# A change to a kernel

A Trainium2 kernel in Tile. Each change is traced through the code before it is run; then its result is given, and at the end why.

## The inputs

From the reference program:

~~~python
D_MODEL = 1024
BATCH = 1
SEQ = 512
DEPTH = 1
N_HEADS = 8
HEAD_DIM = 64
N_KV_GROUPS = 2
HEADS_PER_GROUP = N_HEADS // N_KV_GROUPS
ATTN_WIDTH = N_HEADS * HEAD_DIM
KV_WIDTH = N_KV_GROUPS * HEAD_DIM
CMP_BLOCK = 32
CMP_STRIDE = 16
CMP_HIDDEN = 128
SEL_BLOCK = 64
SEL_TOP = 16
WINDOW = 512
Q_CHUNK = 64
FORCE_BONUS = 1.0e4
NEG_INF = -1.0e30
CONV_CH = 512
CONV_WIDTH = 31
FFN_DIM = 2816
FFN_CONV_WIDTH = 3
NORM_EPS = 1e-6
IN_SIZES = (ATTN_WIDTH, KV_WIDTH, KV_WIDTH, KV_WIDTH, KV_WIDTH, KV_WIDTH, KV_WIDTH,
            3 * N_HEADS, 2 * CONV_CH, 2 * D_MODEL)
N_IN = sum(IN_SIZES)
DEPTH_2 = 2
GRID_W = 64
Q_BLOCK = 128
EPS = 1e-6
ROPE_THETA = 10000.0
A_HEADS = 8
A_KV_HEADS = 2
A_GROUPS = A_HEADS // A_KV_HEADS
A_Q = A_HEADS * HEAD_DIM
A_KV = A_KV_HEADS * HEAD_DIM
A_OUT = A_Q
B_HEADS = 8
B_NOPE = 64
B_ROPE = 32
B_V = 64
B_Q_LORA = 256
B_KV_LORA = 128
B_OUT = B_HEADS * B_V
C_HEADS = 16
C_KV_HEADS = 4
C_GROUPS = C_HEADS // C_KV_HEADS
WINDOW_2 = 128
def setup_inputs(seed=0):
    out = dict(first_inputs(seed))
    for name, value in second_inputs(seed + 1).items():
        if name != "x":
            out[name + "_2"] = value
    return out
def setup_inputs(seed=0):
    import zlib
    import numpy as np
    out = dict(_drawn_inputs(seed))
    spreads = {}
    factors = {'cmp_pe_k': 8.0,
     'cmp_pe_v': 2.926,
     'conv_dw_b': 3.756,
     'conv_ln_g': 2.813,
     'conv_ln_b': 7.92,
     'ffn_dw_b': 4.115,
     'norm_w_2': 8.0,
     'ada_b_2': 4.52,
     'a_q_norm_2': 8.0,
     'a_k_norm_2': 8.0,
     'b_q_lora_norm_2': 8.0,
     'b_kv_lora_norm_2': 8.0,
     'b_w_uq_2': 3.18,
     'b_w_uk_2': 3.374,
     'c_sink_2': 8.0,
     'final_norm_2': 2.842}
    for name, (base, spread) in spreads.items():
        noise = np.random.default_rng([zlib.crc32(name.encode()), seed]).standard_normal(out[name].shape)
        drawn = base * np.exp(spread * noise) if base else spread * noise
        out[name] = __import__('jax').numpy.asarray(drawn.astype(out[name].dtype))
    for name, factor in factors.items():
        out[name] = (out[name] * factor).astype(out[name].dtype)
    return out
~~~

## The kernel

This version passes the check below. Parts that the changes do not touch are left out, as marked.

~~~python
from contextlib import ExitStack
import numpy as np
import concourse.bacc as bacc
import concourse.bass as bass
import concourse.tile as tile
from concourse import mybir
from concourse.bass_utils import run_bass_kernel_spmd
F32 = mybir.dt.float32
F32R = mybir.dt.float32r
I32 = mybir.dt.int32
AF = mybir.ActivationFunctionType
OP = mybir.AluOpType
AX = mybir.AxisListType
S = 512
D = 1024
KT = D // 128
FFN = 2816
FT = FFN // 128
EPS = 1e-6
BIG = 1e30
VEC = {}
for _name, _n in (("g1", 8), ("g2", 8), ("fg", 8), ("fn", 8), ("c", 8), ("nw", 16), ("adab", 48),
                  ("cw", 124), ("cb", 4), ("lng", 4), ("lnb", 4), ("fw", 132), ("fb", 44),
                  ("cqg", 2), ("ckvg", 1), ("pek", 16), ("pev", 16)):
    VEC[_name] = (sum(n for _, n in VEC.values()), _n)
NVEC = sum(n for _, n in VEC.values())
CST = []
# ... lines 28 to 34 left out
NCST = [sum(n for _, n in d.values()) for d in CST]
def build(ctx, tc, I, out):
    nc = tc.nc
    PE, A, V, G = nc.tensor, nc.scalar, nc.vector, nc.gpsimd
    count = [0]
    pools = {}
    PSUM = bass.MemoryType.PSUM
    def pool(name, bufs, space=None):
        p = tc.tile_pool(name=name, bufs=bufs) if space is None else tc.tile_pool(name=name, bufs=bufs, space=space)
        pools[name] = ctx.enter_context(p)
    for name, bufs in (("k", 1), ("x", 8), ("h", 47), ("m", 8), ("p", 10), ("t", 6), ("wr", 2), ("wh", 4),
                       ("wl", 4), ("b", 2), ("r", 1), ("s", 8), ("z", 4)):
        pool(name, bufs)
    for name, bufs in (("pg", 2), ("ps", 3), ("pt", 2), ("po", 1)):
        pool(name, bufs, PSUM)
    def new(p, shape=(128, 512), dt=F32, tag=None):
        count[0] += 1
        return pools[p].tile(list(shape), dt, tag=tag or p, name=f"{p}{count[0]}")
    def f(ap):
        return ap.bitcast(F32)
# ... lines 55 to 57 left out
    X = [new("x") for _ in range(KT)]
    nc.sync.dma_start(X[0], I["xT"][0:128, :])
    nc.sync.dma_start(vec, I["vec"])
    def cv(name, i=0, n=1):
        o = VEC[name][0] + i
        return vec[:, o:o + n]
    def cc(name, i=0, n=None):
        for t, d in zip(cst, CST):
            if name in d:
                o, m = d[name]
                return t[:, o + i:o + i + (m if n is None else n)]
    def load_constants(z):
        cst[z] = new("k", (128, max(NCST[1:])), tag="cstz")
        nc.sync.dma_start(cst[z][:, 0:NCST[z]], I[f"cst{z}"])
    ident = cc("ident")
    ones = new("k", (128, 128), tag="ones")
    V.memset(ones, 1.0)
    wpools = [[("t", "wh", "wl", G), ("t", "wh", "wl", V), ("wr", "wh", "wl", G)]]
    wcount = [0]
    def wload(src, kt, n, p=None, lo_engine=None):
        wcount[0] += 1
        pr, ph, pl, eng = wpools[0][wcount[0] % len(wpools[0])]
        if p:
            ph, pl = p
        raw = new(pr, (128, 512))
        hi = new(ph, (128, 512), F32R)
        lo = new(pl, (128, 512), F32R)
        z = kt * n
        nc.sync.dma_start(raw[:, :z], src.rearrange("p k n -> p (k n)"))
        A.activation(hi[:, :z], raw[:, :z], AF.Copy)
        (lo_engine or eng).tensor_sub(lo[:, :z], raw[:, :z], f(hi[:, :z]))
        return [(hi[:, i * n:(i + 1) * n], lo[:, i * n:(i + 1) * n]) for i in range(kt)]
    def wsplit(src, kt, n, p=None, lo_engine=None):
        w = []
        step = max(1, 512 // n)
        for k in range(0, kt, step):
            w += wload(src[:, k:min(kt, k + step), :], min(kt, k + step) - k, n, p, lo_engine)
        return w
    def mm3(ps, ls, rs, start=True, stop=True):
        n = len(ls)
        for i, ((lh, ll), (rh, rl)) in enumerate(zip(ls, rs)):
            PE.matmul(ps, ll, rh, start=start and i == 0, stop=False)
            PE.matmul(ps, lh, rl, start=False, stop=False)
            PE.matmul(ps, lh, rh, start=False, stop=stop and i == n - 1)
    gcount = [0]
    def gemm_bank():
        return new("pg")
    def wide_bank():
        gcount[0] += 1
        return new(("pg", "ps", "pg", "ps", "ps")[gcount[0] % 5])
    def split(src, scale=None, lo_engine=None, shape=(128, 512), p="h"):
        hi = new(p, shape, F32R)
        lo = new(p, shape, F32R)
        if scale is None:
            A.activation(hi, src, AF.Copy)
            (lo_engine or V).tensor_sub(lo, src, f(hi))
        else:
            A.activation(hi, src, AF.Copy, scale=scale)
            V.scalar_tensor_tensor(lo, src, scale, f(hi), op0=OP.mult, op1=OP.subtract)
        return hi, lo
    def newton(x):
        n = x.shape[1]
        y = new("s", (128, 16))[:, :n]
        t = new("s", (128, 16))[:, :n]
        V.tensor_scalar(y.bitcast(I32), x.bitcast(I32), -0.5, float(0x5F3759DF), op0=OP.mult, op1=OP.add)
        for _ in range(3):
            V.tensor_mul(t, y, y)
            V.scalar_tensor_tensor(t, t, -0.5, x, op0=OP.mult, op1=OP.mult)
            V.scalar_tensor_tensor(y, t, 1.5, y, op0=OP.add, op1=OP.mult)
        return y
    def rsqrt(src, scale, eps):
        x = new("s", (128, 16))[:, :src.shape[1]]
        V.tensor_scalar(x, src, scale, eps, op0=OP.mult, op1=OP.add)
        return newton(x)
    def row_bcast(col, tag="ps"):
        ps = new(tag)
        for i in range(col.shape[1]):
            PE.matmul(ps[:, i * 128:(i + 1) * 128], col[:, i:i + 1].to_broadcast([128, 128]), ident,
                      start=True, stop=True)
        return ps
    def to_sbuf(ps, tag="R"):
        t = new("r", tag=tag)
        V.tensor_copy(t, ps)
        return t
    class Squares:
        def __init__(self, a=0, b=512):
            self.c = slice(a, b)
            self.acc = self.last = None
        def put(self, t):
            if self.acc is None:
                self.acc = t
            else:
                if self.last is not None:
                    if not self.own:
                        t0, self.acc = self.acc, new("z", (128, 542))[:, 0:512]
                        G.tensor_add(self.acc[:, self.c], t0[:, self.c], self.last[:, self.c])
                        self.own = True
                    else:
                        G.tensor_add(self.acc[:, self.c], self.acc[:, self.c], self.last[:, self.c])
                self.last = t
        own = False
        def add(self, src, scale=1.0):
            t = new("p")
            A.activation(t[:, self.c], src[:, self.c], AF.Square, scale=scale)
            self.put(t)
        def sums(self):
            st = new("ps")
            n = 0
            for i in range(self.c.start, self.c.stop, 128):
                PE.matmul(st[:, n:n + 1], self.acc[:, i:i + 128], ones[:, 0:1], start=True, stop=False)
                PE.matmul(st[:, n:n + 1], self.last[:, i:i + 128], ones[:, 0:1], start=False, stop=True)
                n += 1
            return st[:, 0:n]
    def stack_q(src, r0, scale):
        st = new("h", dt=F32R)
        o = 64 - r0
        A.activation(st[r0:r0 + 64], src[r0:r0 + 64], AF.Copy, scale=scale)
        V.scalar_tensor_tensor(st[o:o + 64], src[r0:r0 + 64], scale, f(st[r0:r0 + 64]),
                               op0=OP.mult, op1=OP.subtract)
        return st
    def stack_k(src, r0, n=512, dst=None):
        kh, kl = dst or (new("h", dt=F32R), new("h", dt=F32R))
        o = 64 - r0
        A.activation(kh[r0:r0 + 64, :n], src[r0:r0 + 64, :n], AF.Copy)
        V.tensor_sub(kl[r0:r0 + 64, :n], src[r0:r0 + 64, :n], f(kh[r0:r0 + 64, :n]))
        A.activation(kh[o:o + 64, :n], src[r0:r0 + 64, :n], AF.Copy)
        V.tensor_copy(kl[o:o + 64, :n], f(kl[r0:r0 + 64, :n]))
        return kh, kl
    def stack_v(src, heads, dst):
        s3 = src.rearrange("p (h d) -> p h d", d=64)
        A.activation(dst[:, :, 0:64], s3, AF.Copy)
        V.tensor_sub(dst[:, :, 64:128], s3, f(dst[:, :, 0:64]))
    def transpose_bank(parts):
        ps = new("pt")
        n = 0
        for src, o in parts:
            PE.transpose(ps[:, o:o + 128], src, ident)
            n = max(n, o + 128)
        hi = new("t", dt=F32R)
        lo = new("t", dt=F32R)
        A.activation(hi[:, :n], ps[:, :n], AF.Copy)
        V.tensor_sub(lo[:, :n], ps[:, :n], f(hi[:, :n]))
        return hi, lo
    def pv(o, v, pt, a, b, pa, start, stop):
        for z, t in enumerate(pt):
            PE.matmul(o[:, a:b], v, t[:, pa:pa + b - a], start=start and z == 0, stop=stop and z == 1)
    def o_half(o, head, dst):
        r0 = 64 * (head % 2)
        z = 64 - r0
        t = new("t")
        A.activation(t[r0:r0 + 64], o[z:z + 64], AF.Copy)
        V.tensor_add(dst[r0:r0 + 64], o[r0:r0 + 64], t[r0:r0 + 64])
    xg = []
    w0 = []
    for k in range(KT):
        if k:
            nc.sync.dma_start(X[k], I["xT"][k * 128:(k + 1) * 128, :])
        hi = new("h", dt=F32R)
        lo = new("h", dt=F32R)
        A.activation(hi, X[k], AF.Copy, scale=cv("g1", k))
# ... lines 218 to 232 left out
    R1 = to_sbuf(row_bcast(r1))
    def gemm(src, xs, kt=KT, bank=gemm_bank):
        w = wsplit(src, kt, 128)
        ps = bank()
        mm3(ps, w, xs)
        return ps
    def windows(ps, pe):
        t = new("p")
        V.tensor_mul(t, ps, R1)
        th, tl = split(t, p="p")
        Z = []
# ... lines 244 to 283 left out
        A.activation(hid, hp, AF.Gelu_apprx_tanh, bias=pc)
# ... lines 285 to 289 left out
        return (hh, hl), split(w2r, shape=(128, 64), p="p")
    KB = []
    ZK = windows(pkv[0], cv("pek", 0, 16))
    ZV = windows(pkv[1], cv("pev", 0, 16))
    for b in range(2):
        ps = gemm(I["w_q"][2 + b], xg)
        t = new("p")
        V.tensor_mul(t, ps, R1)
        KB.append([stack_k(t, 0), stack_k(t, 64)])
    def natural(w, xs, n, i, bank=gemm_bank):
        ps = bank()
        mm3(ps[:, 0:n], [(xh[:, i * 128:(i + 1) * 128], xl[:, i * 128:(i + 1) * 128]) for xh, xl in xs], w)
        return ps
    VB = []
    GN = new("k", (128, 4, 24), tag="gates")
    w = wsplit(I["w_v"], KT, 280, ("m", "h"))
    for i in range(4):
        ps = natural(w, xg, 280, i)
# ... lines 308 to 313 left out
    zs, conv = [], []
# ... lines 315 to 329 left out
    def query_pair(m):
        ps = gemm(I["w_q"][4 + m], xg)
        t = new("p")
        V.tensor_mul(t, ps, R1)
        return [stack_q(t, 0, 0.125), stack_q(t, 64, 0.125)]
# ... lines 335 to 355 left out
        V.tensor_reduce(out=mx, in_=p3, op=OP.max, axis=AX.X)
        V.tensor_tensor(p3, p3, mx.unsqueeze(2).to_broadcast([128, 16, 32]), op=OP.subtract)
        A.activation(p, p, AF.Exp)
        V.tensor_reduce(out=sm, in_=p3, op=OP.add, axis=AX.X)
# ... lines 360 to 363 left out
        G.tensor_tensor(p3, p3, sm.unsqueeze(2).to_broadcast([128, 16, 32]), op=OP.mult)
# ... lines 365 to 368 left out
    QG = [query_pair(0)]
# ... lines 370 to 372 left out
    KC = new("k", (128, 2, 2, 32), F32R, "kc")
    k3 = kp[0:64, 0:64].rearrange("p (g n) -> p g n", g=2)
# ... lines 375 to 379 left out
    VC = []
# ... lines 381 to 389 left out
    def b1_scores(h, b, q, bias):
        g = h // 4
        u = [new("p"), new("p"), new("p")]
        P = [u[0][:, 0:128], u[1][:, 0:256], u[0][:, 128:512], u[2][:, 0:512]]
        for i in range(4):
# ... lines 395 to 400 left out
            p = P[i]
            V.tensor_tensor_reduce(out=p, in0=ps[:, :w], in1=bias[:, (3 - i) * 128:512], op0=OP.add, op1=OP.min,
                                   scale=-1.0, scalar=3e38, accum_out=nm[:, 0:1])
            A.activation(p, p, AF.Exp, bias=nm[:, 0:1], scale=-1.0, accum_out=sm[:, 0:1])
            V.reciprocal(sm[:, 1:2], sm[:, 0:1])
            V.tensor_mul(sm[:, 1:2], sm[:, 1:2], GN[:, i, h * 3 + 1 + b:h * 3 + 2 + b])
            G.tensor_scalar(p, p, sm[:, 1:2], 0.0, op0=OP.mult, op1=OP.add)
        return P
    def b1_values(h, b, P, o, pct, dst):
        v = 2 * b + h // 4
        pt = transpose_bank([(P[i][:, 0:128], i * 128) for i in range(4)])
# ... lines 412 to 417 left out
        if b == 1:
            j = 32 * (h % 4)
            for z in range(2):
                PE.matmul(o, VC[h // 4][j:j + 32, 0, :], pct[z][j:j + 32, :], start=False, stop=z == 1)
            o_half(o, h, dst)
    wpools[0] = [("wr", "wh", "wl", G)]
    OF = []
    prev = None
    for h in range(8):
# ... lines 427 to 437 left out
        for b in range(2):
            P = b1_scores(h, b, qs[h % 4], bias)
# ... lines 440 to 445 left out
    OS = [split(t, lo_engine=G) for t in OF]
    def merge_gates(m):
        gts = []
        for b in range(2):
            ps = gemm(I["w_g"][2 * m + b], xg)
            t = new("m" if m < 4 else "h")
            V.tensor_mul(t, ps, R1)
            gts.append(t)
        return gts
    GM = [merge_gates(m) for m in range(8)]
    for t in range(1, 31):
        for c in range(4):
            V.scalar_tensor_tensor(conv[c], zs[c][:, t:t + 512], cv("cw", c * 31 + t), conv[c],
                                   op0=OP.mult, op1=OP.add)
    total = Squares()
    for c in range(4):
        total.put(conv[c])
    mp = new("ps")
    PE.matmul(mp, ones, total.acc, start=True, stop=False)
    PE.matmul(mp, ones, total.last, start=False, stop=True)
    total = Squares()
    for c in range(4):
        V.scalar_tensor_tensor(conv[c], mp, -1.0 / 512, conv[c], op0=OP.mult, op1=OP.add)
        total.add(conv[c])
    RV = to_sbuf(row_bcast(rsqrt(total.sums(), 1.0 / 512, EPS)), "R'")
    ZS = []
    for c in range(4):
        V.tensor_mul(conv[c], conv[c], RV)
        A.activation(conv[c], conv[c], AF.Silu, scale=cv("lng", c), bias=cv("lnb", c))
        ZS.append(split(conv[c], lo_engine=G))
    MG = []
    for m in range(KT):
        gts = GM[m]
        w = wsplit(I["w_br"][m], 8, 128)
        for b, src in enumerate((OS, ZS)):
            A.activation(gts[b], gts[b], AF.Sigmoid)
            ps = wide_bank()
            mm3(ps, w[4 * b:4 * b + 4], src)
            V.tensor_mul(gts[b], ps, gts[b])
        G.tensor_add(gts[0], gts[0], gts[1])
        MG.append(split(gts[0]))
    HG = []
    total = Squares()
    for m in range(KT):
        ps = gemm(I["w_o"][m], MG, bank=wide_bank)
        V.tensor_add(X[m], X[m], ps)
        HG.append(split(X[m], cv("g2", m)))
        total.add(X[m])
    R2 = to_sbuf(row_bcast(rsqrt(total.sums(), 1.0 / D, EPS), "po"), "R'")
    ca = new("k", (128, 8), tag="ca")
    A.activation(ca, cv("c", 0, 8), AF.Silu)
    MD = [new("k", (128, 24), tag=f"md{l}") for l in range(2)]
    def modulation(l, n):
        acc = new("z", (128, 542))[:, 0:512]
        for k in range(KT):
            raw = new("z", (128, 542))[:, 0:512]
            nc.sync.dma_start(raw, I["ada_w"][l, k * 128:(k + 1) * 128, n * 512:(n + 1) * 512])
            if k == 0:
                V.tensor_scalar(acc, raw, ca[:, 0:1], None, op0=OP.mult)
            else:
                V.scalar_tensor_tensor(acc, raw, ca[:, k:k + 1], acc, op0=OP.mult, op1=OP.add)
        mp = new("po")
        for c in range(4):
            PE.matmul(mp[:, c:c + 1], acc[:, c * 128:(c + 1) * 128], ones[:, 0:1], start=True, stop=True)
        V.tensor_add(MD[l][:, 4 * n:4 * n + 4], mp[:, 0:4], cv("adab", 24 * l + 4 * n, 4))
    wpools[0] = [("wr", "wh", "wl", G), ("t", "m", "m", G)]
    for half in range(2):
        ACTV = []
        for j in range(11 * half, 11 * half + 11):
            cs = []
            for b in range(2):
                m = 2 * j + b
# ... lines 518 to 521 left out
                t = new("p")
                A.activation(t, u[:, 0:512], AF.Identity, scale=cv("fw", 3 * m), bias=cv("fb", m))
                for i in (1, 2):
                    V.scalar_tensor_tensor(t, u[:, i:i + 512], cv("fw", 3 * m + i), t, op0=OP.mult, op1=OP.add)
                cs.append(t)
            A.activation(cs[0], cs[0], AF.Silu)
            G.tensor_mul(cs[0], cs[0], cs[1])
            ACTV.append(split(cs[0]))
            if j % 11 < 6:
                modulation(half, j % 11)
        n = 7 if half else 11
        for m in range(KT):
            ps = gemm(I["w_dn"][m][:, 11 * half:11 * half + n, :], ACTV, n, wide_bank)
            V.tensor_add(X[m], X[m], ps)
    wpools[0] = [("wr", "wh", "wl", G)]
    def by_halves(src, k0, k1, xs, evac):
        ws = []
        for th in range(2):
            c = slice(256 * th, 256 * th + 256)
            for m in range(KT):
                if th == 0:
                    ws.append(wsplit(src[m][:, k0:k1, :], k1 - k0, 128, ("h", "h")))
                ps = wide_bank()
                mm3(ps[:, 0:256], ws[m], [(a[:, c], b[:, c]) for a, b in xs])
                evac(th, m, ps[:, 0:256], c)
            yield th, c
    def modulated(k, gain, shift, R, c):
        t = new("p")
        V.scalar_tensor_tensor(t[:, c], X[k][:, c], gain, R, op0=OP.mult, op1=OP.mult)
        if c.start == 0:
            H[k] = (new("h", dt=F32R), new("h", dt=F32R))
        hi, lo = H[k]
        A.activation(hi[:, c], t[:, c], AF.Identity, bias=shift)
        V.scalar_tensor_tensor(lo[:, c], t[:, c], shift, f(hi[:, c]), op0=OP.add, op1=OP.subtract)
    MOD = []
    for l in range(2):
        gn = new("k", (128, 8), tag=f"gnw{l}")
        V.scalar_tensor_tensor(gn, MD[l][:, 8:16], 1.0, cv("nw", 8 * l, 8), op0=OP.add, op1=OP.mult)
        MOD.append((MD[l], gn))
    md, gn = MOD[0]
    fgn = new("k", (128, 8), tag="fgn")
    V.tensor_mul(fgn, gn, cv("fg", 0, 8))
    H = [None] * KT
    sums = [[Squares(256 * th, 256 * th + 256) for _ in range(2)] for th in range(2)]
    def down(th, m, ps, c):
        V.tensor_add(X[m][:, c], X[m][:, c], ps)
        sums[th][0].add(X[m])
        sums[th][1].add(X[m], cv("fg", m))
    for th, c in by_halves(I["w_dn"], 18, 22, ACTV[7:], down):
        v = new("s", (128, 16))[:, 0:4]
        t = new("s", (128, 16))[:, 0:2]
        V.tensor_scalar(v[:, 0:2], sums[th][0].sums(), 1.0 / D, EPS, op0=OP.mult, op1=OP.add)
        V.tensor_scalar(t, v[:, 0:2], EPS, None, op0=OP.mult)
        V.scalar_tensor_tensor(v[:, 2:4], sums[th][1].sums(), 1.0 / D, t, op0=OP.mult, op1=OP.add)
        R = row_bcast(newton(v), "pt")
        for k in range(KT):
            modulated(k, fgn[:, k:k + 1], md[:, k:k + 1], R[:, 256:512], c)
        for k in range(KT):
            V.scalar_tensor_tensor(X[k][:, c], X[k][:, c], cv("fg", k), R[:, 0:256], op0=OP.mult, op1=OP.mult)
    load_constants(2)
    tabs = []
    for name, go in (("q", 0), ("k", 64)):
        for tname in ("axc", "axs"):
            if tname == "axc":
                tab = new("b", (128, 2, 4, 64))
            t = tab[:, 0 if tname == "axc" else 1]
            G.tensor_tensor(t, cc(tname).rearrange("p (i d) -> p i d", d=64),
                            row[:, go:go + 64].unsqueeze(1).to_broadcast([128, 4, 64]), op=OP.mult)
            tabs.append(t)
    tqc, tqs, tkc, tks = tabs
    def rope(dst, src, ctab, stab, heads, d, nb):
        cs = new("p")[:, 0:heads * d].rearrange("p (h d) -> p h d", d=d)
        sn = new("p")[:, 0:heads * d].rearrange("p (h d) -> p h d", d=d)
        V.tensor_tensor(cs, src, ctab.unsqueeze(1).to_broadcast([128, heads, d]), op=OP.mult)
        V.tensor_tensor(sn, src, stab.unsqueeze(1).to_broadcast([128, heads, d]), op=OP.mult)
        for b in range(nb):
            for z in range(2):
                a0 = (2 * b + z) * 16
                b0 = (2 * b + 1 - z) * 16
                V.tensor_tensor(dst[:, :, a0:a0 + 16], cs[:, :, a0:a0 + 16], sn[:, :, b0:b0 + 16], op=OP.add)
    KNT = new("h", (128, 4, 2, 64))
    VA, QN, KN, CN, KR = [], [], [], [], []
    wkv = wsplit(I["w_kv"], KT, 256, ("m", "m"))
    wqa = wsplit(I["w_qa"], KT, 512, ("h", "h"))
    for i in range(4):
        ps = natural(wkv, H, 256, i, wide_bank)
        vt = new("h", (128, 2, 128), F32R)
        stack_v(ps[:, 128:256], 2, vt)
        VA.append(vt)
        ss = new("s", (128, 16), tag="ss")
        t = new("p")
        A.activation(t[:, 0:128], ps[:, 0:128], AF.Square, scale=0.125)
        V.tensor_reduce(out=ss[:, 8:10], in_=t[:, 0:128].rearrange("p (h d) -> p h d", d=64), op=OP.add, axis=AX.X)
        rk = rsqrt(ss[:, 8:10], 1.0, EPS)
        k3 = t[:, 0:128].rearrange("p (h d) -> p h d", d=64)
        V.tensor_tensor(k3, ps[:, 0:128].rearrange("p (h d) -> p h d", d=64),
                        rk.unsqueeze(2).to_broadcast([128, 2, 64]), op=OP.mult)
        kn = KNT[:, i]
        rope(kn, k3, tkc[:, i, :], tks[:, i, :], 2, 64, 2)
        KN.append(kn)
        ps = natural(wqa, H, 512, i, wide_bank)
        t = new("p")
        t3 = t.rearrange("p (h d) -> p h d", d=64)
        A.activation(t, ps, AF.Square, scale=0.125)
        V.tensor_reduce(out=ss[:, 0:8], in_=t3, op=OP.add, axis=AX.X)
        rq = rsqrt(ss[:, 0:8], 1.0, EPS)
        V.tensor_tensor(t3, ps.rearrange("p (h d) -> p h d", d=64), rq.unsqueeze(2).to_broadcast([128, 8, 64]),
                        op=OP.mult)
        qn = new("h")
        rope(qn.rearrange("p (h d) -> p h d", d=64), t3, tqc[:, i, :], tqs[:, i, :], 8, 64, 2)
        QN.append(qn)
    def latent_inputs(w, i):
        ps = natural(w, H, 416, i)
        t = new("p")
        ss = new("s", (128, 16), tag="ss")
        A.activation(t[:, 0:256], ps[:, 0:256], AF.Square, scale=1.0 / 16, accum_out=ss[:, 10:11])
        A.activation(t[:, 256:384], ps[:, 256:384], AF.Square, scale=128 ** -0.5, accum_out=ss[:, 11:12])
        rc = rsqrt(ss[:, 10:12], 1.0, EPS)
        cn = new("h")
        A.activation(cn[:, 0:256], ps[:, 0:256], AF.Copy, scale=rc[:, 0:1])
        A.activation(cn[:, 256:384], ps[:, 256:384], AF.Copy, scale=rc[:, 1:2])
        rope(cn[:, 384:416].unsqueeze(1), ps[:, 384:416].unsqueeze(1), cc("rtc", i * 32, 32), cc("rts", i * 32, 32),
             1, 32, 1)
        CN.append(cn)
    wc = wsplit(I["w_c"], KT, 416, ("h", "h"))
    for i in range(4):
        latent_inputs(wc, i)
    def transposed(srcs, m=128, p="pt"):
        ps = new(p)
        for i, s in enumerate(srcs):
            PE.transpose(ps[0:m, i * 128:(i + 1) * 128], s, ident)
        return ps
    ps = transposed([kn.rearrange("p h d -> p (h d)") for kn in KN])
    KA = [stack_k(ps, 0), stack_k(ps, 64)]
    QS = []
    for m in range(4):
        ps = transposed([qn[:, m * 128:(m + 1) * 128] for qn in QN])
        QS += [stack_q(ps, 0, 0.125), stack_q(ps, 64, 0.125)]
    def dense_scores(qk):
        P = []
        for i in range(4):
# ... lines 663 to 666 left out
            sm = new("s", (128, 2))
            V.reduce_max(out=nm[:, 0:1], in_=ps, axis=AX.X, negate=True)
            p = new("p")
            A.activation(p, ps, AF.Exp, bias=nm[:, 0:1], scale=1.0, accum_out=sm[:, 0:1])
            V.reciprocal(sm[:, 1:2], sm[:, 0:1])
            G.tensor_scalar(p, p, sm[:, 1:2], 0.0, op0=OP.mult, op1=OP.add)
            P.append(p)
        return P
    def dense_values(h, P, vs, dst):
        o = new("po")
        for j in range(4):
            pt = transpose_bank([(P[i][:, j * 128:(j + 1) * 128], i * 128) for i in range(4)])
            pv(o, vs[j], pt, 0, 512, 0, j == 0, j == 3)
        o_half(o, h, dst)
    def gate_tile(src):
        ps = gemm(src, H)
        t = new("m")
        A.activation(t, ps, AF.Silu)
        return t
    CQ, CK, KRP, QB, VM, WK = [], [], [], {}, [], []
    def latent_operands():
        for k in range(2):
            CQ.append(split(transposed([c[:, k * 128:(k + 1) * 128] for c in CN]), cv("cqg", k)))
        CK.append(split(transposed([c[:, 256:384] for c in CN]), cv("ckvg")))
        ps = transposed([c[:, 384:416] for c in CN], 32)
        KRP.extend([new("h", dt=F32R), new("h", dt=F32R)])
        A.activation(KRP[0][64:96], ps[0:32], AF.Copy)
        V.tensor_sub(KRP[1][64:96], ps[0:32], f(KRP[0][64:96]))
    def latent_queries(z):
        w = wsplit(I["w_uq"][z], 2, 384)
        for i in range(4):
            ps = gemm_bank()
            mm3(ps[:, 0:384], [(qh[:, i * 128:(i + 1) * 128], ql[:, i * 128:(i + 1) * 128]) for qh, ql in CQ], w)
            p3 = ps[:, 0:384].rearrange("p (h d) -> p h d", d=96)
            t = new("h", (128, 4, 96))
            A.activation(t[:, :, 0:64], p3[:, :, 0:64], AF.Copy)
            rope(t[:, :, 64:96], p3[:, :, 64:96], cc("rtc", i * 32, 32), cc("rts", i * 32, 32), 4, 32, 1)
            QB[z, i] = t
    def latent_values():
# ... lines 706 to 717 left out
    GT = [None] * 8
    OC = []
    def dense_output(h, P, vs):
        if h % 2 == 0:
            OC.append(new("z", (128, 542))[:, 0:512])
        dst = OC[-1]
        dense_values(h, P, vs, dst)
        if h % 2:
            G.tensor_mul(dst, dst, GT[(h + 8 * (len(OC) > 4)) // 2])
            OC[-1] = split(dst, lo_engine=G)
    P = dense_scores([(QS[0], KA[0][0]), (QS[0], KA[0][1])])
    for h in range(8):
        g2 = (h + 1) // 4
        Pn = dense_scores([(QS[h + 1], KA[g2][0]), (QS[h + 1], KA[g2][1])]) if h < 7 else None
        if h < 4:
            for m in (2 * h, 2 * h + 1):
                GT[m] = gate_tile(I["w_gt"][m])
        dense_output(h, P, [v[:, h // 4, :] for v in VA])
        P = Pn
# ... lines 737 to 744 left out
    def latent_scores(h):
        if h % 2 == 0:
            kpair[0] = gemm_bank()
            o = (h // 2) * 128
            mm3(kpair[0], [(WK[0][0][:, o:o + 128], WK[0][1][:, o:o + 128])], CK)
        r0 = 64 * (h % 2)
        ps = kpair[0]
        kh = new("h", dt=F32R)
        kl = new("h", dt=F32R)
        A.activation(kh[0:64], ps[r0:r0 + 64], AF.Copy)
        V.tensor_sub(kl[0:64], ps[r0:r0 + 64], f(kh[0:64]))
        V.tensor_copy(kh[64:96], f(KRP[0][64:96]))
        V.tensor_copy(kl[64:96], f(KRP[1][64:96]))
        ps = transposed([QB[h // 4, i][:, h % 4, :] for i in range(4)], 96)
        qh = new("h", dt=F32R)
        ql = new("h", dt=F32R)
        A.activation(qh[0:96], ps[0:96], AF.Copy, scale=sc)
        V.scalar_tensor_tensor(ql[0:96], ps[0:96], sc, f(qh[0:96]), op0=OP.mult, op1=OP.subtract)
        return dense_scores([(ql[0:96], kh[0:96]), (qh[0:96], kl[0:96]), (qh[0:96], kh[0:96])])
    def first_half(src, m):
        ps = gemm(src[m][:, 0:4, :], OC[0:4], 4)
        V.scalar_tensor_tensor(X[m], ps, md[:, 16 + m:17 + m], X[m], op0=OP.mult, op1=OP.add)
    P = latent_scores(0)
    for h in range(8):
        Pn = latent_scores(h + 1) if h < 7 else None
        dense_output(h, P, [v[h // 4][:, h % 4, :] for v in VM])
        P = Pn
        if h == 1:
            latent_queries(1)
        first_half(I["w_eo"], h)
    sums = [Squares(0, 256), Squares(256, 512)]
    def attn_out(th, m, ps, c):
        V.scalar_tensor_tensor(X[m][:, c], ps, md[:, 16 + m:17 + m], X[m][:, c], op0=OP.mult, op1=OP.add)
        sums[th].add(X[m])
    H = [None] * KT
    for th, c in by_halves(I["w_eo"], 4, 8, OC[4:], attn_out):
        R = row_bcast(rsqrt(sums[th].sums(), 1.0 / D, EPS), "pt")
        for k in range(KT):
            modulated(k, MOD[1][1][:, k:k + 1], MOD[1][0][:, k:k + 1], R[:, 0:256], c)
    md = MOD[1][0]
    VO = []
    wov = wsplit(I["w_ov"], KT, 256, ("m", "m"))
    for i in range(4):
        ps = natural(wov, H, 256, i, wide_bank)
        vt = new("h", (128, 4, 128), F32R)
        stack_v(ps[:, 0:256], 4, vt)
        VO.append(vt)
    KO = []
    for m in range(2):
        ps = gemm(I["w_ok"][m], H)
        KO += [stack_k(ps, 0), stack_k(ps, 64)]
    qpair = [None]
    def window_scores(h):
# ... lines 798 to 807 left out
        P = [u[0][:, 0:256], u[1][:, 0:384], u[2][:, 0:384], u[0][:, 256:512]]
        for i in range(4):
            a, b = max(0, i - 1) * 128, min(4, i + 2) * 128
            w = b - a
            ps = new("ps")
            for z in range(2):
                PE.matmul(ps[:, :w], q[:, i * 128:(i + 1) * 128], kv[z][:, a:b], start=z == 0, stop=z == 1)
            o = 128 if i == 0 else 0
            p = P[i]
            V.tensor_tensor_reduce(out=p, in0=ps[:, :w], in1=bias[:, o:o + w], op0=OP.add, op1=OP.min,
                                   scale=-1.0, scalar=3e38, accum_out=nm[:, i:i + 1])
            V.tensor_scalar(nm[:, i:i + 1], nm[:, i:i + 1], nsink[:, h:h + 1], None, op0=OP.min)
            A.activation(p, p, AF.Exp, bias=nm[:, i:i + 1], scale=-1.0, accum_out=sm[:, i:i + 1])
        A.activation(sk, nm, AF.Exp, bias=row[:, 128 + h:129 + h], scale=1.0)
        V.tensor_add(sm, sm, sk)
        V.reciprocal(sm, sm)
        for i in range(4):
            G.tensor_scalar(P[i], P[i], sm[:, i:i + 1], 0.0, op0=OP.mult, op1=OP.add)
        return P
    def window_values(h, P, dst):
        o = new("po")
        def blk(i, j):
            c = (j - max(0, i - 1)) * 128
            return P[i][:, c:c + 128]
        def v(j):
            return VO[j][:, h // 4, :]
# ... lines 834 to 839 left out
        pv(o, v(2), pt, 128, 512, 0, False, True)
        o_half(o, h, dst)
    nsink = new("k", (128, 16), tag="nsink")
    V.tensor_scalar(nsink, row[:, 128:144], -1.0, None, op0=OP.mult)
    OC = []
    P = window_scores(0)
    for h in range(16):
        Pn = window_scores(h + 1) if h < 15 else None
        if h % 2 == 0:
            dst = new("z", (128, 542))[:, 0:512]
            gt = gate_tile(I["w_og"][h // 2])
        window_values(h, P, dst)
        if h % 2:
            G.tensor_mul(dst, dst, gt)
            OC.append(split(dst, lo_engine=G))
        P = Pn
        if h >= 8:
            first_half(I["w_oo"], h - 8)
    sums = [Squares(0, 256), Squares(256, 512)]
    for th, c in by_halves(I["w_oo"], 4, 8, OC[4:], attn_out):
        R = row_bcast(rsqrt(sums[th].sums(), 1.0 / D, EPS), "pt")
        for m in range(KT):
            V.scalar_tensor_tensor(X[m][:, c], X[m][:, c], cv("fn", m), R[:, 0:256], op0=OP.mult, op1=OP.mult)
            nc.sync.dma_start(out[m * 128:(m + 1) * 128, c], X[m][:, c])
def _cols(v):
    return v.reshape(-1, 128).T
def _kxn(w):
    k, n = w.shape
    return w.reshape(k // 128, 128, n).transpose(1, 0, 2)
def _mtiles(w):
    k, n = w.shape
    return w.reshape(k // 128, 128, n // 128, 128).transpose(2, 1, 0, 3)
def _constants():
# ... lines 873 to 875 left out
    c["sl1"] = np.tile(2.0 ** (-8.0 * np.arange(1, 9) / 8), (128, 1))
    c["sl2"] = np.tile(2.0 ** (-8.0 * np.arange(1, 17) / 16), (128, 1))
# ... lines 878 to 888 left out
    def table(pos):
        ang = pos.astype(np.float32)[:, :, None] * inv.astype(np.float32)
        return np.cos(ang), np.sin(ang)
# ... lines 892 to 899 left out
def _arrays(a):
    w = a["w_in"][0]
    q, kc, vc, ks, vs, kw, vw, gn, ua, ug, ga, gb = np.split(
        w, [512, 640, 768, 896, 1024, 1152, 1280, 1304, 1816, 2328, 3352], axis=1)
    r = {}
    def weave(x, y):
        x, y = _mtiles(x), _mtiles(y)
        return np.stack([x, y], 1).reshape((-1,) + x.shape[1:])
    r["xT"] = a["x"][0].T
    r["w_u"] = weave(ua, ug)
# ... lines 910 to 920 left out
    r["w_dn"] = _mtiles(a["ffn_w_down"][0])
# ... lines 922 to 932 left out
    r["w_eo"] = _mtiles(a["even_w_out_2"][0])
# ... lines 934 to 938 left out
    r["w_oo"] = _mtiles(a["odd_w_out_2"][0])
    def woven(x):
        x = x.reshape(2, FT, 128, -1)
        return x.transpose(2, 1, 0, 3).reshape(128, -1)
    def pe(x):
        return x.reshape(2, 16, 64).transpose(0, 2, 1).reshape(128, 16)
# ... lines 945 to 961 left out
def kernel(**inputs):
    arrays = _arrays({k: np.asarray(v) for k, v in inputs.items()})
    nc = bacc.Bacc("TRN2", target_bir_lowering=False, num_devices=1)
    I = {}
    for name, x in arrays.items():
        I[name] = nc.dram_tensor(name, x.shape, mybir.dt.from_np(x.dtype), kind="ExternalInput").ap()
    out = nc.dram_tensor("out", (D, S), F32, kind="ExternalOutput").ap()
    with tile.TileContext(nc) as tc, ExitStack() as ctx:
        build(ctx, tc, I, out)
    r = run_bass_kernel_spmd(nc, [arrays], core_ids=[0])
    return np.ascontiguousarray(r.results[0]["out"].T)[None]
~~~

## The check

Each version is built for the chip and then run in the instruction-level simulator with its race detector on. The run must end, and the outputs must be finite and agree with the reference within bounds. A version can fail by a data race, a semaphore race, a deadlock, NaN or inf, wrong values, a read of memory that it has not written, or a refusal by the build. The simulator fills memory that was never written with NaN and refuses most reads of bytes that still belong to an earlier tile. Tile gives a tile its slot at its first write; tiles of one tag take their slots in the order in which the code first writes them, while other ready work may be reordered; a deadlock over slots is found when the kernel is built.

## Change 1, to the kernel above

~~~diff
--- before.py
+++ after.py
@@ -74,7 +74,7 @@
     V.memset(ones, 1.0)
     wpools = [[("t", "wh", "wl", G), ("t", "wh", "wl", V), ("wr", "wh", "wl", G)]]
     wcount = [0]
-    def wload(src, kt, n, p=None, lo_engine=None):
+    def wload(src, kt, n, p=None):
         wcount[0] += 1
         pr, ph, pl, eng = wpools[0][wcount[0] % len(wpools[0])]
         if p:
@@ -85,13 +85,13 @@
         z = kt * n
         nc.sync.dma_start(raw[:, :z], src.rearrange("p k n -> p (k n)"))
         A.activation(hi[:, :z], raw[:, :z], AF.Copy)
-        (lo_engine or eng).tensor_sub(lo[:, :z], raw[:, :z], f(hi[:, :z]))
+        eng.tensor_sub(lo[:, :z], raw[:, :z], f(hi[:, :z]))
         return [(hi[:, i * n:(i + 1) * n], lo[:, i * n:(i + 1) * n]) for i in range(kt)]
-    def wsplit(src, kt, n, p=None, lo_engine=None):
+    def wsplit(src, kt, n, p=None):
         w = []
         step = max(1, 512 // n)
         for k in range(0, kt, step):
-            w += wload(src[:, k:min(kt, k + step), :], min(kt, k + step) - k, n, p, lo_engine)
+            w += wload(src[:, k:min(kt, k + step), :], min(kt, k + step) - k, n, p[k // step] if isinstance(p, list) else p)
         return w
     def mm3(ps, ls, rs, start=True, stop=True):
         n = len(ls)
@@ -117,8 +117,8 @@
         return hi, lo
     def newton(x):
         n = x.shape[1]
-        y = new("s", (128, 16))[:, :n]
-        t = new("s", (128, 16))[:, :n]
+        y = new("s", (128, 20))[:, :n]
+        t = new("s", (128, 20))[:, :n]
         V.tensor_scalar(y.bitcast(I32), x.bitcast(I32), -0.5, float(0x5F3759DF), op0=OP.mult, op1=OP.add)
         for _ in range(3):
             V.tensor_mul(t, y, y)
@@ -126,7 +126,7 @@
             V.scalar_tensor_tensor(y, t, 1.5, y, op0=OP.add, op1=OP.mult)
         return y
     def rsqrt(src, scale, eps):
-        x = new("s", (128, 16))[:, :src.shape[1]]
+        x = new("s", (128, 20))[:, :src.shape[1]]
         V.tensor_scalar(x, src, scale, eps, op0=OP.mult, op1=OP.add)
         return newton(x)
     def row_bcast(col, tag="ps"):
@@ -150,10 +150,10 @@
                 if self.last is not None:
                     if not self.own:
                         t0, self.acc = self.acc, new("z", (128, 542))[:, 0:512]
-                        G.tensor_add(self.acc[:, self.c], t0[:, self.c], self.last[:, self.c])
+                        V.tensor_add(self.acc[:, self.c], t0[:, self.c], self.last[:, self.c])
                         self.own = True
                     else:
-                        G.tensor_add(self.acc[:, self.c], self.acc[:, self.c], self.last[:, self.c])
+                        V.tensor_add(self.acc[:, self.c], self.acc[:, self.c], self.last[:, self.c])
                 self.last = t
         own = False
         def add(self, src, scale=1.0):
@@ -452,11 +452,13 @@
             V.tensor_mul(t, ps, R1)
             gts.append(t)
         return gts
-    GM = [merge_gates(m) for m in range(8)]
-    for t in range(1, 31):
-        for c in range(4):
-            V.scalar_tensor_tensor(conv[c], zs[c][:, t:t + 512], cv("cw", c * 31 + t), conv[c],
-                                   op0=OP.mult, op1=OP.add)
+    GM = []
+    for m in range(7):
+        GM.append(merge_gates(m))
+        for t in range(1 + 30 * m // 7, 1 + 30 * (m + 1) // 7):
+            for c in range(4):
+                V.scalar_tensor_tensor(conv[c], zs[c][:, t:t + 512], cv("cw", c * 31 + t), conv[c],
+                                       op0=OP.mult, op1=OP.add)
     total = Squares()
     for c in range(4):
         total.put(conv[c])
@@ -467,12 +469,13 @@
     for c in range(4):
         V.scalar_tensor_tensor(conv[c], mp, -1.0 / 512, conv[c], op0=OP.mult, op1=OP.add)
         total.add(conv[c])
+    GM += [merge_gates(m) for m in range(7, 8)]
     RV = to_sbuf(row_bcast(rsqrt(total.sums(), 1.0 / 512, EPS)), "R'")
     ZS = []
     for c in range(4):
         V.tensor_mul(conv[c], conv[c], RV)
         A.activation(conv[c], conv[c], AF.Silu, scale=cv("lng", c), bias=cv("lnb", c))
-        ZS.append(split(conv[c], lo_engine=G))
+        ZS.append(split(conv[c]))
     MG = []
     for m in range(KT):
         gts = GM[m]
@@ -530,20 +533,23 @@
             if j % 11 < 6:
                 modulation(half, j % 11)
         n = 7 if half else 11
+        if half:
+            wpools[0] = [("wr", "wh", "wl", G), ("t", "wh", "wl", G)]
         for m in range(KT):
             ps = gemm(I["w_dn"][m][:, 11 * half:11 * half + n, :], ACTV, n, wide_bank)
             V.tensor_add(X[m], X[m], ps)
-    wpools[0] = [("wr", "wh", "wl", G)]
-    def by_halves(src, k0, k1, xs, evac):
+    def by_halves(src, k0, k1, xs, evac, raw):
         ws = []
+        wpools[0] = [(raw, "h", "h", G), (raw, "h", "h", V)]
         for th in range(2):
             c = slice(256 * th, 256 * th + 256)
             for m in range(KT):
                 if th == 0:
-                    ws.append(wsplit(src[m][:, k0:k1, :], k1 - k0, 128, ("h", "h")))
+                    ws.append(wsplit(src[m][:, k0:k1, :], k1 - k0, 128))
                 ps = wide_bank()
                 mm3(ps[:, 0:256], ws[m], [(a[:, c], b[:, c]) for a, b in xs])
                 evac(th, m, ps[:, 0:256], c)
+            wpools[0] = [("wr", "wh", "wl", G)]
             yield th, c
     def modulated(k, gain, shift, R, c):
         t = new("p")
@@ -567,7 +573,8 @@
         V.tensor_add(X[m][:, c], X[m][:, c], ps)
         sums[th][0].add(X[m])
         sums[th][1].add(X[m], cv("fg", m))
-    for th, c in by_halves(I["w_dn"], 18, 22, ACTV[7:], down):
+    xr = []
+    for th, c in by_halves(I["w_dn"], 18, 22, ACTV[7:], down, "t"):
         v = new("s", (128, 16))[:, 0:4]
         t = new("s", (128, 16))[:, 0:2]
         V.tensor_scalar(v[:, 0:2], sums[th][0].sums(), 1.0 / D, EPS, op0=OP.mult, op1=OP.add)
@@ -576,8 +583,13 @@
         R = row_bcast(newton(v), "pt")
         for k in range(KT):
             modulated(k, fgn[:, k:k + 1], md[:, k:k + 1], R[:, 256:512], c)
-        for k in range(KT):
-            V.scalar_tensor_tensor(X[k][:, c], X[k][:, c], cv("fg", k), R[:, 0:256], op0=OP.mult, op1=OP.mult)
+        r0 = new("r", tag=("R", "R'")[th])
+        A.activation(r0[:, c], R[:, 0:256], AF.Copy)
+        xr.append((r0, c))
+        if th == 0:
+            wpools[0] = [("t", "wh", "wl", G), ("wr", "wh", "wl", V)]
+            wkv = wsplit(I["w_kv"], KT, 256, ("m", "m"))
+            wqa = wsplit(I["w_qa"], KT, 512, [("h", "h")] * 2 + [("z", "z")] * 2 + [("h", "h")] * 4)
     load_constants(2)
     tabs = []
     for name, go in (("q", 0), ("k", 64)):
@@ -594,56 +606,64 @@
         sn = new("p")[:, 0:heads * d].rearrange("p (h d) -> p h d", d=d)
         V.tensor_tensor(cs, src, ctab.unsqueeze(1).to_broadcast([128, heads, d]), op=OP.mult)
         V.tensor_tensor(sn, src, stab.unsqueeze(1).to_broadcast([128, heads, d]), op=OP.mult)
-        for b in range(nb):
-            for z in range(2):
-                a0 = (2 * b + z) * 16
-                b0 = (2 * b + 1 - z) * 16
-                V.tensor_tensor(dst[:, :, a0:a0 + 16], cs[:, :, a0:a0 + 16], sn[:, :, b0:b0 + 16], op=OP.add)
+        d5, c5, s5 = [t.rearrange("p h (b z d) -> p (h b) z d", b=nb, z=2) for t in (dst, cs, sn)]
+        for z in range(2):
+            V.tensor_tensor(d5[:, :, z], c5[:, :, z], s5[:, :, 1 - z], op=OP.add)
     KNT = new("h", (128, 4, 2, 64))
     VA, QN, KN, CN, KR = [], [], [], [], []
-    wkv = wsplit(I["w_kv"], KT, 256, ("m", "m"))
-    wqa = wsplit(I["w_qa"], KT, 512, ("h", "h"))
-    for i in range(4):
+    ss = new("s", (128, 40), tag="ss")
+    def key_values(i):
         ps = natural(wkv, H, 256, i, wide_bank)
         vt = new("h", (128, 2, 128), F32R)
         stack_v(ps[:, 128:256], 2, vt)
         VA.append(vt)
-        ss = new("s", (128, 16), tag="ss")
         t = new("p")
         A.activation(t[:, 0:128], ps[:, 0:128], AF.Square, scale=0.125)
-        V.tensor_reduce(out=ss[:, 8:10], in_=t[:, 0:128].rearrange("p (h d) -> p h d", d=64), op=OP.add, axis=AX.X)
-        rk = rsqrt(ss[:, 8:10], 1.0, EPS)
-        k3 = t[:, 0:128].rearrange("p (h d) -> p h d", d=64)
-        V.tensor_tensor(k3, ps[:, 0:128].rearrange("p (h d) -> p h d", d=64),
-                        rk.unsqueeze(2).to_broadcast([128, 2, 64]), op=OP.mult)
+        V.tensor_reduce(out=ss[:, 10 * i + 8:10 * i + 10], in_=t[:, 0:128].rearrange("p (h d) -> p h d", d=64),
+                        op=OP.add, axis=AX.X)
         kn = KNT[:, i]
-        rope(kn, k3, tkc[:, i, :], tks[:, i, :], 2, 64, 2)
+        rope(kn, ps[:, 0:128].rearrange("p (h d) -> p h d", d=64), tkc[:, i, :], tks[:, i, :], 2, 64, 2)
         KN.append(kn)
+    def queries(i):
         ps = natural(wqa, H, 512, i, wide_bank)
         t = new("p")
-        t3 = t.rearrange("p (h d) -> p h d", d=64)
         A.activation(t, ps, AF.Square, scale=0.125)
-        V.tensor_reduce(out=ss[:, 0:8], in_=t3, op=OP.add, axis=AX.X)
-        rq = rsqrt(ss[:, 0:8], 1.0, EPS)
-        V.tensor_tensor(t3, ps.rearrange("p (h d) -> p h d", d=64), rq.unsqueeze(2).to_broadcast([128, 8, 64]),
-                        op=OP.mult)
+        V.tensor_reduce(out=ss[:, 10 * i:10 * i + 8], in_=t.rearrange("p (h d) -> p h d", d=64), op=OP.add, axis=AX.X)
         qn = new("h")
-        rope(qn.rearrange("p (h d) -> p h d", d=64), t3, tqc[:, i, :], tqs[:, i, :], 8, 64, 2)
+        rope(qn.rearrange("p (h d) -> p h d", d=64), ps.rearrange("p (h d) -> p h d", d=64), tqc[:, i, :],
+             tqs[:, i, :], 8, 64, 2)
         QN.append(qn)
+    for i in range(4):
+        if i % 2 == 0:
+            key_values(i)
+            key_values(i + 1)
+        queries(i)
+        if i % 2:
+            rs = rsqrt(ss[:, 10 * i - 10:10 * i + 10], 1.0, EPS)
+            for z in range(2):
+                r = rs[:, 10 * z:10 * z + 10].unsqueeze(2)
+                k3 = KN[i - 1 + z]
+                V.tensor_tensor(k3, k3, r[:, 8:10].to_broadcast([128, 2, 64]), op=OP.mult)
+                q3 = QN[i - 1 + z].rearrange("p (h d) -> p h d", d=64)
+                V.tensor_tensor(q3, q3, r[:, 0:8].to_broadcast([128, 8, 64]), op=OP.mult)
     def latent_inputs(w, i):
         ps = natural(w, H, 416, i)
         t = new("p")
-        ss = new("s", (128, 16), tag="ss")
-        A.activation(t[:, 0:256], ps[:, 0:256], AF.Square, scale=1.0 / 16, accum_out=ss[:, 10:11])
-        A.activation(t[:, 256:384], ps[:, 256:384], AF.Square, scale=128 ** -0.5, accum_out=ss[:, 11:12])
-        rc = rsqrt(ss[:, 10:12], 1.0, EPS)
+        ss = new("s", (128, 16))
+        A.activation(t[:, 0:256], ps[:, 0:256], AF.Square, scale=1.0 / 16, accum_out=ss[:, 0:1])
+        A.activation(t[:, 256:384], ps[:, 256:384], AF.Square, scale=128 ** -0.5, accum_out=ss[:, 1:2])
+        rc = rsqrt(ss[:, 0:2], 1.0, EPS)
         cn = new("h")
         A.activation(cn[:, 0:256], ps[:, 0:256], AF.Copy, scale=rc[:, 0:1])
         A.activation(cn[:, 256:384], ps[:, 256:384], AF.Copy, scale=rc[:, 1:2])
         rope(cn[:, 384:416].unsqueeze(1), ps[:, 384:416].unsqueeze(1), cc("rtc", i * 32, 32), cc("rts", i * 32, 32),
              1, 32, 1)
         CN.append(cn)
-    wc = wsplit(I["w_c"], KT, 416, ("h", "h"))
+    for r0, c in xr:
+        for k in range(KT):
+            G.tensor_mul(X[k][:, c], X[k][:, c], r0[:, c])
+            G.tensor_scalar(X[k][:, c], X[k][:, c], cv("fg", k), 0.0, op0=OP.mult, op1=OP.add)
+    wc = wsplit(I["w_c"], KT, 416, [("m", "m")] * 4 + [("h", "h")] * 3 + [("wh", "wl")])
     for i in range(4):
         latent_inputs(wc, i)
     def transposed(srcs, m=128, p="pt"):
@@ -777,7 +797,7 @@
         V.scalar_tensor_tensor(X[m][:, c], ps, md[:, 16 + m:17 + m], X[m][:, c], op0=OP.mult, op1=OP.add)
         sums[th].add(X[m])
     H = [None] * KT
-    for th, c in by_halves(I["w_eo"], 4, 8, OC[4:], attn_out):
+    for th, c in by_halves(I["w_eo"], 4, 8, OC[4:], attn_out, "m"):
         R = row_bcast(rsqrt(sums[th].sums(), 1.0 / D, EPS), "pt")
         for k in range(KT):
             modulated(k, MOD[1][1][:, k:k + 1], MOD[1][0][:, k:k + 1], R[:, 0:256], c)
@@ -856,7 +876,7 @@
         if h >= 8:
             first_half(I["w_oo"], h - 8)
     sums = [Squares(0, 256), Squares(256, 512)]
-    for th, c in by_halves(I["w_oo"], 4, 8, OC[4:], attn_out):
+    for th, c in by_halves(I["w_oo"], 4, 8, OC[4:], attn_out, "m"):
         R = row_bcast(rsqrt(sums[th].sums(), 1.0 / D, EPS), "pt")
         for m in range(KT):
             V.scalar_tensor_tensor(X[m][:, c], X[m][:, c], cv("fn", m), R[:, 0:256], op0=OP.mult, op1=OP.mult)
~~~

### Trace

**Step 1. Hunks in order.**
1. `wload`/`wsplit`: `lo_engine` dropped; `p` may be a list indexed by `k // step`.
2. `newton`, `rsqrt`: tag `s` tiles widen from 16 to 20 floats.
3. `Squares.put`: adds move from G to V; the accumulator is still `new("z", (128, 542))`.
4. `GM` and the convolution taps interleave for m 0..6; gate pair 7 comes after `total.add`.
5. `ZS` split: subtraction on V.
6. Second FFN half: weight pools become `wr`/`t` with `wh`, `wl`. `by_halves` takes `raw`, sets `wpools` to h pairs, resets before each yield.
7. `down` loop: copies R into `r0` (tags `R`, `R'`), and at th 0 loads `wkv` into `m` and `wqa` into `h` and `z`.
8. `rope`: two adds through `(h b) z d` views.
9. `key_values`, `queries`: normalization after rope, one `ss` of 40 floats.
10. `latent_inputs`: `ss` in tag `s`, columns 0..1.
11. X scaling moves to G after the queries; `wc` uses a pool list.
12. The two later `by_halves` calls pass "m".

**Step 2. Does any caller still pass `lo_engine` to `wsplit`?** Printed calls pass none: `wsplit(src, kt, 128)`, `wsplit(I["w_v"], KT, 280, ("m", "h"))`, `wsplit(I["w_uq"][z], 2, 384)`. The other `lo_engine=` uses go to `split`, which keeps it. `latent_values` is left out and may hold another call; nothing is guessed there.

**Step 3. Are all 30 taps still applied once?** m=0 gives `range(1, 5)`, m=3 gives 1+90//7=13 to 1+120//7=18, m=6 gives 26 to 31. Ends meet, and taps 1..30 are each met once. `GM` has 7 entries, then entry 7 is appended before `MG` reads `GM[7]`. Pairs 0..3 fill the 8 `m` slots, and pairs 4..7 use `h`, as before.

**Step 4. V in place of G in `put`.** Operands are SBUF float tiles, legal for VectorE. The dependency is tracked through tile accesses. The number of z tiles per Squares is unchanged: first put sets `acc`, the second sets `last`, the third allocates one z tile.

**Step 5. `by_halves` weights.** `w_dn` 18:22 has k1-k0=4, n=128, step=4, so one `wload` per m and one h pair. Eight m give 16 h tiles in `ws`, all read again in th 1. The generator body for th 0 finishes all eight evacuations, then yields, then the caller's body runs, and only then does th 1 start.

**Step 6. Slots taken in the caller's body at th 0.** `wkv`: n=256, step=2, 4 loads, 8 tiles in `m` out of 8. The last readers are `key_values(3)`. Nothing in th 1 of the down projection takes `m`, so that tag raises no cycle by itself.
`wqa`: n=512, step=1, loads k=0..7. The list is h,h,z,z,h,h,h,h. For k=2 and k=3, `ph, pl = p` gives z, z, and `hi = new(ph, ...)`, `lo = new(pl, ...)` take tag `z` since `tag=tag or p`. That is 2 loads × 2 tiles = 4 z tiles. The pool line reads `("z", 4)`.

**Step 7. Who needs z next, and when are those four freed?** The four tiles are read by `natural(wqa, H, 512, i, wide_bank)` for i=0..3. Call i=3 reads `xh[:, 384:512]`, and call i=2 reads 256:384. Those H columns are written by `modulated(..., c)` with c = 256:512, that is in the caller's body at th 1. This needs `R = row_bcast(newton(v), "pt")`, and v needs `sums[1][0].sums()` and `sums[1][1].sums()`.
By hand for `sums[1][0]` in th 1: m=0 puts `acc`=t. m=1 sets `last`=t. At m=2 `last` is not None and `own` is False, so `new("z", (128, 542))` is made and the add writes it first. `sums[1][1]` does the same at m=2. Both need z slots, and in the code both come after the four `wqa` z tiles, which th 0's body writes before th 1 begins.

**Step 8. Could the accumulators get a slot anyway?** Earlier z users are `modulation` and the two accumulators of `sums[0]`; these free after their last reads, and the four `wqa` tiles then take all four slots. First writes within a tag follow code order, so `sums[1]`'s tiles cannot slip ahead of them. Other tiles cannot lend a slot, since the tag is its own. The chain is then: accumulator waits for a release of a `wqa` z tile; that release waits for `queries(3)`; that waits for H columns 256:512; those wait for `sums[1]`; that waits for the accumulator. The cycle closes and no engine choice opens it. In the earlier code `wqa` was loaded after both halves and only into `h`, so this ring did not exist.

**Step 9. Pressure on `h` at the same place.** `ACTV[7:]` 8 + `ws` 16 + H 16 = 40, plus 12 from `wqa` = 52 over 47 slots. Does this lock on its own? th 1 takes no h tile, and each `ws[m]` pair frees after its th 1 matmuls, so later `wqa` tiles could wait for those. That resolves where th 1 runs, and is only a delay. It is not the fault.

**Step 10. Remaining places.** `rope`: for d=64, nb=2, strides are h 64, b 32, z 16, so `(h b)` merges with step 32 and count 2×heads. For nb=1, b has size 1 and h keeps its stride. The halves pair as before: z=0 uses sine part 1, z=1 part 0. Rotation is linear, so scaling by a per-row, per-head factor afterwards gives the same result.
`ss` columns: 10i..10i+7 for queries, 10i+8, 10i+9 for keys. At i=1 the read is 0:20, all written by `key_values(0)`, `(1)` and `queries(0)`, `(1)`; at i=3 it is 20:40. `newton` width 20 fits n=20.
`r0`: tag `R` last held R1, whose last readers are the gates, and `R'` held R2, read in the FFN. `G.tensor_mul(X..., r0[:, c])` has SBUF operands only. It precedes `first_half`'s use of X.
`wc`: 8 entries for 8 loads; `("m","m")`×4 waits for `wkv`, whose readers are already issued. These lie after the ring.
Space: `s` and `ss` grow by 1 KiB; the total includes constants left out.

**Step 11. Weighing.** The z ring is certain from printed counts: 4 slots, 4 long-lived weight tiles, then two accumulators on which those weights' last reader depends. It appears when slots are assigned, before any simulated value. Other places close or are delays. The forecast is a deadlock over tag `z` found at build.

Verdict before the run: it deadlocks (chance of passing: 4 in 100).

### Result

The version deadlocked.

~~~text
DeadlockException: Deadlock detected!
Tile b2917_11811 (needed by I-11812, InstTensorScalarPtr from kernel.py::823) is waiting for a slot of tag 'b' of pool 'b' (bufs=2); all of that tag's slots are held by b1921_8084, b1922_8087.
Tile z1886_7910 (needed by I-7911, InstTensorTensor from kernel.py::153) is waiting for a slot of tag 'z' of pool 'z' (bufs=4); all of that tag's slots are held by z1861_7823, z1862_7824, z1864_7829, z1865_7830.
Tile p1896_7970 (needed by I-7971, InstActivation from kernel.py::161) is waiting for a slot of tag 'p' of pool 'p' (bufs=10); all of that tag's slots are held by p1879_7872, p1880_7874, p1882_7890, p1883_7892, p1885_7908, p1887_7912, p1890_7930, p1891_7933, p1893_7950, p1894_7953.
Tile m1972_8449 (needed by I-8452, InstActivation from kernel.py::87) is waiting for a slot of tag 'm' of pool 'm' (bufs=8); all of that tag's slots are held by m1843_7787, m1844_7788, m1846_7793, m1847_7794, m1849_7799, m1850_7800, m1852_7805, m1853_7806.
Tile wr1977_8460 (needed by I-8463, InstDMACopy from kernel.py::86) is waiting for a slot of tag 'wr' of pool 'wr' (bufs=2); all of that tag's slots are held by wr1971_8448, wr1974_8454.
If the tiles on a line above must be live at the same time, raise bufs= for their tag or give some of them another tag.
  line 989, in kernel: with tile.TileContext(nc) as tc, ExitStack() as ctx:
~~~

## Trying a fix

Steps 6 to 8 found this ring. On the message's `z` line, z1861, z1862, z1864 and z1865 are the four `wqa` tiles, and z1886, from line 153, is a `sums[1]` accumulator. A repair can leave `z` two slots; `h` frees slots during th 1.

~~~diff
--- before.py
+++ after.py
@@ -590,5 +590,5 @@
             wpools[0] = [("t", "wh", "wl", G), ("wr", "wh", "wl", V)]
             wkv = wsplit(I["w_kv"], KT, 256, ("m", "m"))
-            wqa = wsplit(I["w_qa"], KT, 512, [("h", "h")] * 2 + [("z", "z")] * 2 + [("h", "h")] * 4)
+            wqa = wsplit(I["w_qa"], KT, 512, ("h", "h"))
     load_constants(2)
     tabs = []
~~~

With no weights in `z`, both accumulators find slots and th 1 can finish. The `h` demand becomes 8 + 16 + 16 + 16 = 56 over 47, but th 1 takes no new `h` tile and its matmuls release `ws` and `ACTV[7:]`, so the late `wqa` tiles only wait. The `b`, `m`, `wr` and `p` lines look downstream. Left-out lines or a later tag could still hide a second fault. Chance of passing: 84 in 100.

The patched version passed the check.

The run confirms that no slot cycle remains and that values and races pass in the simulator; the patched version was not run on a chip. The patch cures the fault. It gives up the two `("z", "z")` loads, so more early `wqa` tiles may wait for `h` slots during th 1, and it keeps the early load itself. Loading `wqa` after both halves would also break the ring, at the price of that early load. The other hunks passed only together.

## Why change 1 failed

The deciding rule, with its order from the stated check and its holders from the message: tiles of one tag get slots in first-write order, and a slot stays held until its tile's last use. A tile that the holders' last readers depend on must therefore not wait in the same tag while such holders have all its slots. Before the change, `wqa` was loaded after both halves and only into `h`, so no `wqa` weight stood before the accumulators in `z`.

On a chip. The build stops while the instructions are being ordered, so no program exists and nothing reaches a chip.

The trace in hindsight. Steps 6 to 8 decided it, and the message's `z` line bears them out. Step 9's doubt is settled too: its count of 40 plus 12 against 47 `h` slots recounts correctly, `h` is not among the message's waits, and the patched version puts all 16 `wqa` tiles there, 56 in all, without locking. Step 2 left a possible call in the unseen `latent_values` open; the patched version keeps `wload` and `wsplit` without `lo_engine` and passes, so no such call harms it. No second fault showed.

To carry over. When a load is moved ahead of a loop's second half, count for each tag the moved tiles that live until after that half plus the tiles of that half that are live at one time, including those made inside helpers such as `Squares.put`, against `bufs`. A count above `bufs` locks only where no held slot can be released before the waiting tile gets one, as in `z`; in `h` the 56 over 47 passed, because th 1 releases slots and takes none.
